# A change to a kernel

A Trainium2 kernel in raw Bass. Each change is traced through the code before it is run; then its result is given, and at the end why.

## The inputs

From the reference program:

~~~python
D_MODEL = 1024
BATCH = 1
SEQ = 512
DEPTH = 1
D_MIX = D_MODEL
D_A = D_MIX // 2
D_B = D_MIX - D_A
CHUNK = 128
H_A = 4
HD_A = D_A // H_A
H_B = 4
HD_B = D_B // H_B
CONV_W = 31
D_FF = 4 * D_MODEL
IN_COLS = 2 * D_A + 2 * D_B
EPS = 1e-6
HEAD_DIM = 64
DSA_HEADS = 8
DIFF_HEADS = 4
DIFF_DIM = 64
IDX_HEADS = 8
IDX_DIM = 64
TOPK_MAX = 256
D_FF_2 = 4 * D_MODEL
ROPE_THETA = 10000.0
Q_BLOCK = 128
NEG = -1e30
DSA_W = DSA_HEADS * HEAD_DIM
DIFF_W = DIFF_HEADS * 2 * DIFF_DIM
MIX_W = DSA_W + DIFF_W
IN_SIZES = (DSA_W, DSA_W, DSA_W,
            IDX_HEADS * IDX_DIM, IDX_DIM, IDX_HEADS,
            DIFF_W, DIFF_W, DIFF_W)
IN_COLS_2 = int(sum(IN_SIZES))
SPLIT_POINTS = tuple(int(v) for v in np.cumsum(IN_SIZES)[:-1])
f32 = jnp.float32
_drawn_inputs = setup_inputs
def setup_inputs(seed=0):
    out = dict(first_inputs(seed))
    for name, value in second_inputs(seed + 1).items():
        if name != "x":
            out[name + "_2"] = value
    return out
def setup_inputs(seed=0):
    import zlib
    import numpy as np
    out = dict(_drawn_inputs(seed))
    spreads = {}
    factors = {'sgu_ln_g': 9.54,
     'sgu_ln_b': 23.607,
     'conv_ln_b': 3.391,
     'g_post_mix_2': 3.989,
     'g_pre_mlp_2': 12.617,
     'g_post_mlp_2': 45.136,
     'g_diff_sub_2': 12.129,
     'lambda_q1_2': 43.528,
     'lambda_k1_2': 200.0,
     'lambda_q2_2': 2.781,
     'sgu_b': 3.059}
    for name, (base, spread) in spreads.items():
        noise = np.random.default_rng([zlib.crc32(name.encode()), seed]).standard_normal(out[name].shape)
        drawn = base * np.exp(spread * noise) if base else spread * noise
        out[name] = __import__('jax').numpy.asarray(drawn.astype(out[name].dtype))
    for name, factor in factors.items():
        out[name] = (out[name] * factor).astype(out[name].dtype)
    return out
~~~

## The kernel

This version passes the check below. Parts that the changes do not touch are left out, as marked.

~~~python
from contextlib import ExitStack
import math
import numpy as np
import concourse.bass as bass
from concourse import mybir
F32 = mybir.dt.float32
F32R = mybir.dt.float32r
ALU = mybir.AluOpType
ACT = mybir.ActivationFunctionType
P = 128
D = 1024
S = 512
KT = D // P
TB = S // P
FF = 4 * D
FT = FF // P
FH = FT // 2
TAPS = 31
PAD = TAPS - 1
POOL_TAPS = 10
HEADS = 8
HD = 64
TOPK = 128
DIFF_HEADS = 4
EPS = 1e-6
NEG = -1e30
TAKEN = -3e38
LAM_INIT = 0.8 - 0.6 * math.exp(0.0)
IDX_SCALE = (8 ** -0.5) * (64 ** -0.5)
ATT_SCALE = 64 ** -0.5
SLOTS = 4
WARM_MIDDLE, WARM_END = 4, 1
POOL_TILES = 2
C_GLU = 0
C_V = C_GLU + 8
C_U = C_V + 4
C_OUT1 = C_U + 4
C_FF1 = C_OUT1 + 8
C_IDXK = C_FF1 + 4 * FH
C_QI = C_IDXK + 1
C_QD = C_QI + 4
C_KD = C_QD + 4
C_VD = C_KD + 4
C_VA = C_VD + 4
C_QA = C_VA + 4
C_KA = C_QA + 4
C_OUT2 = C_KA + 4
C_FF2 = C_OUT2 + 8
CHUNKS = C_FF2 + 4 * FH
# ... lines 50 to 52 left out
E_VD = E_P2 + 13
E_VA = E_VD + 4
E_QA = E_VA + 4
E_OUT2 = E_QA + 8
E_FF2 = E_OUT2 + 16
DIFF_TILES = DIFF_HEADS * TB
TILES = DIFF_TILES + HEADS * TB
FILL_FROM = 21
SPREAD_AT = {11: 0, 12: 1, 19: 2, 21: 3}
HIGH_AT = {18: 0, 19: 1, 20: 2, 22: 3}
OUT2_BANKS = (0, 6, 2, 3)
X1_BANKS = (4, 5, 6, 3)
STEPS_AFTER = (2, 1, 1, 1, 1, 1, 1, 1)
def pieces_at(n):
    if n < FILL_FROM:
        return range(0)
    doubled = (26, 30, 34, 38)
    first = n - FILL_FROM + sum(d < n for d in doubled)
    return range(first, first + 1 + (n in doubled))
def tile_of(n):
    if n < DIFF_TILES:
        return True, n // TB, n % TB
    return False, (n - DIFF_TILES) // TB, n % TB
def score_tile(n):
    return 2 * n if n < DIFF_TILES else DIFF_TILES + n
COLS = {}
# ... lines 79 to 84 left out
NCOLS = _at
ROW_LNG, ROW_LNB, ROW_BS, ROW_LAM = 0, S, 2 * S, 3 * S
NROWS = 3 * S + 4 * HD
def build(nc, a):
    ctx = ExitStack()
    with ctx:
        place = [nc.sbuf_base + (-nc.sbuf_base) % 64]
        def size(shape):
            return 4 * int(np.prod(shape[1:]))
        def at(name, shape, dt, offset):
            return nc.alloc_sbuf_tensor_at(name, shape, dt, offset=offset)
        def sb(name, shape, dt=F32):
            offset = place[0]
            place[0] += size(shape) + (-size(shape)) % 32
            return at(name, shape, dt, offset)
        def sem(name):
            return ctx.enter_context(nc.semaphore(name))
# ... lines 102 to 111 left out
        ident = sb("ident", [P, P])
# ... lines 113 to 115 left out
        inv = sb("inv", [P, 2])
        eps = sb("eps", [P, 1])
# ... lines 118 to 120 left out
        sq = [sb(f"sq{i}", [P, S]) for i in range(2)]
        diag = sb("diag", [P, TB, P])
        sd = sb("sd", [P, 8])
        rn = sb("rn", [P, 8])
        rn1 = sb("rn1", [P, TB])
        fgp = sb("fgp", [P, KT])
        tmp = [sb(f"tmp{i}", [P, S]) for i in range(4)]
        tmb = [sb(f"tmb{i}", [P, S]) for i in range(4)]
        ss2 = tmp[2]
        mvs = sb("mvs", [P, TB, 8])
        stats = sb("stats", [P, TB, 8])
        max8 = sb("max8", [P, 3, 8])
        wnat = sb("wnat", [P, TB, 32])
        soft = sb("soft", [P, 32])
        diff_gain = sb("diff_gain", [P, 1])
        nlam = sb("nlam", [P, 8])
        behind = place[0]
        half = FH // 2 * S * 4
        ug = at("ug", [P, 4, S], F32, uh_at + half)
        vg = at("vg", [P, TB, 512], F32, uh_at + half + 8192)
        conv_a = at("conv_a", [P, 2, S], F32, ul_at + half)
        conv_o = at("conv_o", [P, 2, S], F32, ul_at + half + 4096)
        cm = at("cm", [P, 2, S], F32, ul_at + half + 8192)
        sguw = at("sguw", [P, 4, P], F32, ul_at + half + 12288)
        conv_p = at("conv_p", [P, S], F32, ul_at + half + 14336)
        rows = at("rows", [P, NROWS], F32, behind)
        gpad = at("gpad", [P, 4, PAD + S], F32, behind + 7296)
# ... lines 148 to 152 left out
        va = at("va", [P, TB, 512], F32, ul_at)
# ... lines 154 to 165 left out
        probs = [probs4[:, i] for i in range(4)] + [probs5[:], probs6[:]]
# ... lines 167 to 170 left out
        bank = [ctx.enter_context(nc.psum_tensor(f"bank{i}", [P, S], F32)) for i in range(8)]
        NB = bank[7]
# ... lines 173 to 184 left out
        sums_done, sd_ready, diag_ready, bc_done, bc_used = (
            sem("sums_done"), sem("sd_ready"), sem("diag_ready"), sem("bc_done"), sem("bc_used"))
# ... lines 187 to 190 left out
        dve_chain = sem("dve_chain")
        sig_ready, glu_ready, conv_step = sem("sig_ready"), sem("glu_ready"), sem("conv_step")
        centered, cm_ready, head_sq, silu_ready = (
            sem("centered"), sem("cm_ready"), sem("head_sq"), sem("silu_ready"))
# ... lines 195 to 201 left out
        natural_done, even_out_done = sem("natural_done"), sem("even_out_done")
        gain_ready, second_mean, lam_dots, x3_ready = (
            sem("gain_ready"), sem("second_mean"), sem("lam_dots"), sem("x3_ready"))
        tables_scaled, rope_step, rope_ready = sem("tables_scaled"), sem("rope_step"), sem("rope_ready")
        rope_moved = [sem("rope_moved_even"), sem("rope_moved_odd")]
        ki_ready, ki_moved, wi_transposed, wnat_ready = (
            sem("ki_ready"), sem("ki_moved"), sem("wi_transposed"), sem("wnat_ready"))
        logit_done, relu_out, score_step, top_step = (
            sem("logit_done"), sem("relu_out"), sem("score_step"), sem("top_step"))
        scores_done, shifted, exp_done, probs_ready, turned, pT_ready, pv_done, o_kept = (
            sem("scores_done"), sem("shifted"), sem("exp_done"), sem("probs_ready"), sem("turned"),
            sem("pT_ready"), sem("pv_done"), sem("o_kept"))
        lam_exp = sem("lam_exp")
        ym_gained, y_scaled, y_gained, x4_step = sem("ym_gained"), sem("y_scaled"), sem("y_gained"), sem("x4_step")
        result_step, pool_result, stored = sem("result_step"), sem("pool_result"), sem("stored")
        def col(name, k, n=1):
            return cols[:, COLS[name] + k:COLS[name] + k + n]
        block = ctx.enter_context(nc.Block())
        @block.sync
        def _(sp):
            stream = a["wstream"]
            for k in range(KT):
                for c in {0: (0,), 2: (1,)}.get(k, ()):
                    sp.dma_start(raw[c][:], stream[c]).then_inc(raw_loaded[c], 16)
                sp.dma_start(x[:, k], a["xT"][k]).then_inc(x_loaded[k], 16)
# ... lines 227 to 246 left out
        def _(pool):
            nc.gpsimd.memset(ident[:], 0.0).then_inc(consts_ready, 1)
            nc.gpsimd.memset(mask[:], 0.0).then_inc(consts_ready, 1)
            nc.gpsimd.memset(center[:], -1.0 / P).then_inc(consts_ready, 1)
# ... lines 251 to 257 left out
            nc.gpsimd.memset(ones[:], 1.0).then_inc(consts_ready, 1)
            nc.gpsimd.memset(inv[:, 0:1], 1.0 / D).then_inc(consts_ready, 1)
            nc.gpsimd.memset(inv[:, 1:2], 1.0 / P).then_inc(consts_ready, 1)
            nc.gpsimd.memset(eps[:], EPS).then_inc(consts_ready, 1)
            nc.gpsimd.memset(gpad[:, :, 0:PAD], 0.0).then_inc(consts_ready, 1)
            def high(c):
                nc.gpsimd.tensor_scalar(wh[c][:], raw[c][:], 1.0, 1.0, ALU.mult, ALU.mult).then_inc(high_ready, 1)
            def low(c):
                nc.gpsimd.tensor_tensor(wl[c][:], raw[c][:], wh[c][:].bitcast(F32), ALU.subtract
                                        ).then_inc(split_ready, 1)
# ... lines 268 to 286 left out
            def split_rounds(first, last):
                with pool.Fori(first, last) as i:
                    for c in range(SLOTS):
                        pool.wait_ge(raw_loaded[c], i * 16 + 16)
                        pool.wait_ge(chunk_done, i * SLOTS + (c - SLOTS + 1))
                        pool.sem_inc(slot_open, 1)
                        high(c)
                        pool.wait_ge(high_ready, i * SLOTS + (c + 1))
                        low(c)
            def split_chunk(n):
                pool.wait_ge(raw_loaded[n % SLOTS], 16 * (n // SLOTS + 1))
                pool.wait_ge(chunk_done, n - SLOTS + 1)
                high(n % SLOTS)
                pool.wait_ge(high_ready, n + 1)
                low(n % SLOTS)
            def glu(j):
                pool.wait_ge(sig_ready, j + 1)
                pool.wait_ge(glu_ready, j)
                nc.gpsimd.tensor_tensor(gpad[:, j, PAD:], gpad[:, j, PAD:], tmb[j][:], ALU.mult).then_inc(glu_ready, 1)
            def head_low(h):
                pool.wait_ge(mixb_high, h + 1)
                nc.gpsimd.tensor_tensor(ul[:, 4 + h], tmb[2 + h % 2][:], uh[:, 4 + h].bitcast(F32), ALU.subtract
                                        ).then_inc(mixb_low, 1)
# ... lines 310 to 324 left out
            def v_shift():
                for t in range(TB):
                    pool.wait_ge(v_gained, t + 1)
                    nc.gpsimd.tensor_tensor(vg[:, t], vg[:, t], rows[:, ROW_LNB:ROW_LNB + S], ALU.add
                                            ).then_inc(v_done, 1)
# ... lines 330 to 349 left out
            split_rounds(last_round + 1, C_FF2 // SLOTS + 1)
            pool.wait_ge(bc_used, 13)
            pool.wait_ge(ym_gained, KT)
            pool.wait_ge(y_scaled, 1)
            for k in range(1, KT):
                nc.gpsimd.tensor_tensor(ym[:, k], ym[:, k], rb[:], ALU.mult).then_inc(y_scaled, 1)
            split_rounds(C_FF2 // SLOTS + 1, CHUNKS // SLOTS)
            for n in range(CHUNKS // SLOTS * SLOTS, CHUNKS):
                split_chunk(n)
            pool.wait_ge(bc_used, 15)
            for j in range(POOL_TILES):
                k = KT - POOL_TILES + j
                nc.gpsimd.tensor_tensor(y[:, k], y[:, k], rb[:], ALU.mult).then_inc(pool_result, 1)
                pool.wait_ge(pool_result, 2 * j + 1)
                nc.gpsimd.tensor_tensor(x[:, k], x[:, k], y[:, k], ALU.add).then_inc(pool_result, 1)
        @block.tensor
        def _(pe):
            mm = nc.tensor.matmul
            def three(out, wh_, wl_, mh, ml, start, stop):
                mm(out, wh_, mh, start=start, stop=False)
                mm(out, wh_, ml, start=False, stop=False)
                return mm(out, wl_, mh, start=False, stop=stop)
            def chunk_transposed(s, out, mh, ml, operand=None, tiles0=0, start=True, stop=True, hooks={}):
                for k in range(8):
                    if operand is not None:
                        pe.wait_ge(operand[0], operand[1] + k + 1)
                    ks = slice(k * P, k * P + P)
                    last = three(out, wh[s][:, ks], wl[s][:, ks], mh[:, tiles0 + k], ml[:, tiles0 + k],
                                 start and k == 0, stop and k == 7)
                    if k in hooks:
                        hooks[k]()
                last.then_inc(chunk_done, 1)
            def group_natural(n0, b0, before, between=()):
                for j in range(4):
# ... lines 384 to 399 left out
                    for stage in between[j:j + 1]:
                        stage()
            def several(n0, banks, operand, between=None, evacuated_before=None, lag=0):
                for turn in range(8 + lag * (len(banks) - 1)):
                    for c, b in enumerate(banks):
# ... lines 405 to 409 left out
                        pe.wait_ge(operand[0], operand[1] + k + 1)
                        if n0 + c == 0 and k == 0:
                            pe.wait_ge(half_split, 1)
                        if k == (4 if n0 + c == 0 else 0):
                            pe.wait_ge(split_ready, n0 + c + 1)
                        if k == 0 and evacuated_before is not None:
                            pe.wait_ge(evacuated, evacuated_before + c + 1)
                        last = three(bank[b][:], wh[s][:, ks], wl[s][:, ks], xh[:, k], xl[:, k], k == 0, k == 7)
                        if k == 7:
                            last.then_inc(chunk_done, 1)
                    if between is not None:
                        between(turn)
            def norm_sums(i, src, which, ready, count, src2=None, at=0):
                if i >= 1 and at == 0:
                    pe.wait_ge(bc_used, i)
                pe.wait_ge(ready, count)
                for t in range(TB):
                    last = mm(NB[:, at + t:at + t + 1], src[:, t * P:t * P + P], inv[:, which:which + 1],
                              start=True, stop=True)
                if src2 is not None:
                    for t in range(TB):
                        last = mm(NB[:, 4 + t:5 + t], src2[:, t * P:t * P + P], inv[:, which:which + 1],
                                  start=True, stop=True)
                last.then_inc(sums_done, 1)
            def norm_sums_last(i, count):
                pe.wait_ge(bc_used, i)
                pe.wait_ge(sq_added, count - 1)
                pe.wait_ge(sq_ready, count)
                for t in range(TB):
                    mm(NB[:, t:t + 1], ss[:, t * P:t * P + P], inv[:, 0:1], start=True, stop=False)
                    last = mm(NB[:, t:t + 1], sq[1][:, t * P:t * P + P], inv[:, 0:1], start=False, stop=True)
                last.then_inc(sums_done, 1)
            def norm_spread(i):
                pe.wait_ge(diag_ready, i + 1)
                mm(NB[:], ones[:], diag[:].rearrange("p a b -> p (a b)"), start=True, stop=True).then_inc(bc_done, 1)
            def conv_center(h):
                if h:
                    pe.wait_ge(cm_ready, h)
                pe.wait_ge(conv_step, (h + 1) * TAPS - (POOL_TAPS if h == 3 else 0))
                mm(bank[4][:], center[:], conv_a[:, h % 2], start=True, stop=False)
                if h == 3:
                    pe.wait_ge(conv_pool, POOL_TAPS)
                    mm(bank[4][:], center[:], conv_p[:], start=False, stop=False)
                mm(bank[4][:], center[:], conv_o[:, h % 2], start=False, stop=True).then_inc(centered, 1)
            def mix_tokens(h):
                if h == 0:
# ... lines 456 to 466 left out
            def keep_warm(turns):
                for _ in range(turns):
                    mm(bank[0][:], ones[:], mask[:], start=True, stop=True)
# ... lines 470 to 593 left out
            def project(n, u, operand=None):
                pe.wait_ge(split_ready, n + 1)
                pe.wait_ge(evacuated, E_P2 + u - 3)
                chunk_transposed(n % SLOTS, bank[u % 4][:], xh, xl, operand=operand)
            def logits(i0):
                for i in range(i0, i0 + 4):
                    tb, h = 1 + i // HEADS, i % HEADS
                    N = (tb + 1) * P
# ... lines 602 to 634 left out
            def scores(n):
                diff, h, tb = tile_of(n)
                N = (tb + 1) * P
# ... lines 638 to 645 left out
                for g in ((2 * h, 2 * h + 1) if diff else (h,)):
# ... lines 647 to 650 left out
                    mm(bank[4 + i % 2][:, 0:N], q[r, g // 2, tb * P:tb * P + P], k[r, g // 2, 0:N],
                       start=True, stop=True).then_inc(scores_done, 1)
            def turn(n):
                diff, h, tb = tile_of(n)
                pe.wait_ge(probs_ready, n + 1)
                if n == DIFF_TILES:
                    pe.wait_ge(evacuated, E_OUT2)
                elif n:
                    pe.wait_ge(pT_ready, n if diff else n - 1)
                out = bank[3 if diff or n % 2 else 0]
                for j in range(tb + 1):
                    last = nc.tensor.transpose(out[:, j * P:j * P + P], probs[2 * (n % 3)][:, j * P:j * P + P], ident[:])
                last.then_inc(turned, 1)
            def values(n):
                diff, h, tb = tile_of(n)
                if diff:
                    out, v, cs = bank[1 if h == 3 else 6][:], vd, slice(h * P, h * P + P)
                    if tb == 0 and h == 3:
                        pe.wait_ge(evacuated, E_OUT2)
                    elif tb == 0 and h:
                        pe.wait_ge(o_kept, h)
                else:
                    pair = h // 2
                    out = bank[(6, 1)[pair % 2]][64 * (h % 2):64 * (h % 2) + 64]
                    v, cs = va, slice(h * HD, h * HD + HD)
                    if tb == 0 and h in (0, 2):
                        pe.wait_ge(o_kept, 3 if h == 0 else 4)
                    elif tb == 0 and h % 2 == 0 and h:
                        pe.wait_ge(xl_ready, 3 * KT + 4 + pair - 1)
                pe.wait_ge(pT_ready, n + 1)
                for j in range(tb + 1):
                    last = mm(out[:, tb * P:tb * P + P], v[:, j, cs], pT[n % 2][:, j * P:j * P + P],
                              start=j == 0, stop=j == tb)
                last.then_inc(pv_done, 1)
            def out2_part(o, k, slot, out):
                pe.wait_ge(xl_ready, 3 * KT + (k + 4) % 8 + 1)
                ws = slice(k % 4 * 256 + o % 2 * P, k % 4 * 256 + o % 2 * P + P)
                return three(out[:], wh[slot][:, ws], wl[slot][:, ws], xh[:, k], xl[:, k], k % 4 == 0, k % 4 == 3)
            def out2_piece(piece):
                o, k = divmod(piece, 4)
                n = C_OUT2 + o // 2
                if k == 0:
                    if o % 2 == 0:
                        pe.wait_ge(split_ready, n + 1)
                    if o == 1:
                        pe.wait_ge(bc_used, 12)
                    if o >= 2:
                        pe.wait_ge(evacuated, E_OUT2 + o - 1)
# ... lines 699 to 701 left out
            def step(n):
                if n + 2 <= DIFF_TILES:
                    scores(n + 2)
                if DIFF_TILES < n + 3 < TILES:
                    scores(n + 3)
                for piece in pieces_at(n):
                    out2_piece(piece)
                if 0 <= n < TILES:
                    turn(n)
                if n >= 1:
                    values(n - 1)
                if n % 4 == 1 and 1 <= n // 4 <= DIFF_HEADS:
                    h = n // 4 - 1
                    norm_sums(8 + h, sq[h % 2], 1, head_sq, 5 + h, at=4 * (h % 2))
                if n in SPREAD_AT:
                    h = SPREAD_AT[n]
                    pe.wait_ge(bc_used, 8 + h)
                    norm_spread(8 + h)
            step(-2)
            step(-1)
            n = 0
            for c, steps in enumerate(STEPS_AFTER):
                pe.wait_ge(split_ready, C_QA + c + 1)
                pe.wait_ge(evacuated, E_QA + max(c - 2, 0))
                chunk_transposed((C_QA + c) % SLOTS, bank[c % 3][:], xh, xl)
                for _ in range(steps):
# ... lines 728 to 760 left out
        def _(act):
            A = nc.scalar.activation
            act.dma_start(cols[:], a["cols"]).then_inc(cols_loaded, 16)
            act.wait_ge(consts_ready, 11)
            A(soft[:, 0:1], eps[:], ACT.Sqrt).then_inc(table_loaded, 1)
            def norm_sd(i):
                act.wait_ge(sums_done, i + 1 if i < 7 else i)
                A(sd[:, 0:TB], NB[:, 0:TB], ACT.Sqrt, bias=eps[:]).then_inc(sd_ready, 1)
            def norm_rb(i, out, first=None):
                act.wait_ge(bc_done, i + 1)
                if first is not None:
                    act.wait_ge(*first)
                A(out[:], NB[:], ACT.Copy).then_inc(bc_used, 1)
            squares = [0]
            def square(src, scale=1.0):
                i = squares[0]
                if i >= 2:
                    act.wait_ge(sq_added, i - 1)
                A(sq[i % 2][:], src, ACT.Square, scale=scale).then_inc(sq_ready, 1)
                squares[0] += 1
            act.wait_ge(cols_loaded, 16)
# ... lines 782 to 797 left out
            def sigmoid(j):
                act.wait_ge(evacuated, 2 * j + 2)
                A(tmb[j][:], tmp[j][:], ACT.Sigmoid).then_inc(sig_ready, 1)
            def head_in(h):
                act.wait_ge(centered, h + 1)
                if h >= 2:
                    act.wait_ge(bc_used, h)
                    act.wait_ge(sums_done, h)
                A(sq[h % 2][:], bank[4][:], ACT.Square).then_inc(head_sq, 1)
                A(cm[:, h % 2], bank[4][:], ACT.Copy).then_inc(cm_ready, 1)
            def head_out(h):
                act.wait_ge(bc_used, h + 2)
                if h >= 2:
                    act.wait_ge(mixb_low, h - 1)
                else:
                    act.wait_ge(glu_ready, h + 3)
                out = bank[4] if h == 3 else tmb[2 + h % 2]
                A(out[:], tmp[2 + h % 2][:], ACT.Silu, scale=col("conv_g", h), bias=col("conv_lb", h)
                  ).then_inc(silu_ready, 1)
                act.wait_ge(silu_ready, h + 1)
                A(uh[:, 4 + h], out[:], ACT.Copy).then_inc(mixb_high, 1)
            def u_gelu(j):
                act.wait_ge(evacuated, E_U + j + 1)
                A(ug[:, j], tmp[j % 2][:], ACT.Gelu).then_inc(u_ready, 1)
            def v_gelu(t):
                if t < 3:
                    act.wait_ge(natural_done, t + 1)
                else:
                    act.wait_ge(chunk_done, C_V + 4)
                A(vg[:, t], bank[t][:], ACT.Gelu, scale=rn1[:, t:t + 1]).then_inc(evacuated, 1)
            def a_high(h):
                act.wait_ge(mix_used, h + 1)
                A(uh[:, h], bank[h][:], ACT.Copy).then_inc(mixa_high, 1)
# ... lines 831 to 840 left out
            for t in range(TB):
                A(vg[:, t], vg[:, t], ACT.Identity, scale=mvs[:, t, 3:4], bias=mvs[:, t, 4:5]).then_inc(v_normed, 1)
            u_gelu(0)
            u_gelu(1)
# ... lines 845 to 849 left out
            for h in range(4):
                a_high(h)
            A(soft[:, 0:1], eps[:], ACT.Sqrt).then_inc(table_loaded, 1)
            head_in(2)
            norm_sd(3)
            head_out(2)
            A(soft[:, 0:1], eps[:], ACT.Sqrt).then_inc(table_loaded, 1)
            head_in(3)
            norm_sd(4)
            head_out(3)
            A(soft[:, 0:1], eps[:], ACT.Sqrt).then_inc(table_loaded, 1)
            for k in range(KT):
                act.wait_ge(x1_ready, k + 1)
# ... lines 863 to 870 left out
            def hidden(e0, u0):
                for h in range(2):
                    with act.Fori(0, FH // 4) as r:
                        for c in range(4):
                            act.wait_ge(evacuated, r * 4 + (e0 + h * FH + c + 1))
                            if u0 or h:
                                act.wait_ge(ul_ready, r * 4 + (u0 + h * FH + c - 3))
                            A(tmb[c][:], tmp[c][:], ACT.Square).then_inc(square_ready, 1)
                            A(uh[:, bass.ds(r * 4 + c, 1), :].rearrange("p a n -> p (a n)"), tmp[c][:], ACT.Square
                              ).then_inc(uh_ready, 1)
# ... lines 881 to 888 left out
            act.wait_ge(second_mean, 1)
            A(sd[:, 4:8], rn[:, 4:8], ACT.Sqrt, bias=eps[:]).then_inc(sd_ready, 1)
            act.wait_ge(lam_dots, 2)
            A(nlam[:, 2:4], nlam[:, 0:2], ACT.Exp).then_inc(lam_exp, 1)
            norm_rb(6, rb)
            norm_rb(7, rb2)
            def move_rope(g, dst, m):
                act.wait_ge(rope_ready, g + 1)
                for hh in range(4):
                    for part in range(2):
                        p0 = 64 * (hh % 2) + 32 * part
                        act.dma_start(dst[p0:p0 + 32, 2 * m + hh // 2], ropey[32 * hh:32 * hh + 32, g % 2, part]
                                      ).then_inc(rope_moved[g % 2], 16)
# ... lines 902 to 909 left out
            def relu(i0):
                for i in range(i0, i0 + 4):
                    N = (2 + i // HEADS) * P
                    act.wait_ge(logit_done, i + 1)
                    if i >= 4:
                        act.wait_ge(score_step, i - 3)
                    else:
                        act.wait_ge(sq_added, 4 * KT)
                    A(relus[i % 4][:, 0:N], bank[4 + i % 4][:, 0:N], ACT.Relu).then_inc(relu_out, 1)
            def natural(dst, n0, before):
                for t in range(TB):
                    if t < 3:
                        act.wait_ge(natural_done, before + t + 1)
                    else:
                        act.wait_ge(chunk_done, n0 + 4)
                    A(dst[:, t], bank[(1 + t) % 4][:], ACT.Copy, scale=rn1[:, t:t + 1]).then_inc(evacuated, 1)
            relu(0)
            move_rope(2, qd, 0)
            relu(4)
            relu(8)
            move_rope(3, qd, 1)
            relu(12)
            relu(16)
            move_rope(4, kd, 0)
            relu(20)
            move_rope(5, kd, 1)
            natural(vd, C_VD, 3)
            natural(va, C_VA, 6)
            def exp(n):
                diff, h, tb = tile_of(n)
                N = (tb + 1) * P
                for e in range(2 if diff else 1):
                    slot = 2 * (n % 3) + e
                    act.wait_ge(shifted, score_tile(n) + e + 1)
                    A(probs[slot][:, 0:N], probs[slot][:, 0:N], ACT.Exp, scale=-1.0, bias=soft[:, slot:slot + 1],
                      accum_out=soft[:, 8 + slot:9 + slot]).then_inc(exp_done, 1)
            def keep_turned(n):
                diff, h, tb = tile_of(n)
                N = (tb + 1) * P
                act.wait_ge(turned, n + 1)
                if n >= 2:
                    act.wait_ge(pv_done, n - 1)
                else:
                    act.wait_ge(score_step, 24)
                A(pT[n % 2][:, 0:N], bank[3 if diff or n % 2 else 0][:, 0:N], ACT.Copy).then_inc(pT_ready, 1)
            def keep_output(h):
                act.wait_ge(pv_done, 4 * (h + 1))
                if h == 0:
                    act.wait_ge(ki_moved, 64)
                    act.wait_ge(rope_ready, 6)
                if h >= 2:
                    act.wait_ge(sums_done, 6 + h)
                A(kept[h][:], bank[1 if h == 3 else 6][:], ACT.Copy).then_inc(o_kept, 1)
                act.wait_ge(o_kept, h + 1)
                A(sq[h % 2][:], kept[h][:], ACT.Square).then_inc(head_sq, 1)
            def step(n):
                if 0 <= n < TILES:
# ... lines 967 to 969 left out
                for piece in pieces_at(n):
                    o, k = divmod(piece, 4)
                    if k == 3:
                        if o % 2:
                            act.wait_ge(chunk_done, C_OUT2 + o // 2 + 1)
                        else:
                            act.wait_ge(even_out_done, o // 2 + 1)
                        A(ym[:, o], bank[(2, 7)[o % 2]][:], ACT.Copy).then_inc(evacuated, 1)
                if n % 4 == 0 and 1 <= n // 4 <= DIFF_HEADS:
                    keep_output(n // 4 - 1)
                if n in (9, 17):
                    act.wait_ge(sums_done, n // 8 * 2 + 7)
                    A(sd[:, 0:8], NB[:, 0:8], ACT.Sqrt, bias=eps[:]).then_inc(sd_ready, 1)
                if n in HIGH_AT:
                    h = HIGH_AT[n]
                    act.wait_ge(chunk_done, C_OUT2)
                    act.wait_ge(bc_used, 9 + h)
                    A(xh[:, 4 + h], kept[h][:], ACT.Copy).then_inc(xh_ready, 1)
                if n > DIFF_TILES and n % 8 == 0:
                    pair = (n - DIFF_TILES) // 8 - 1
                    act.wait_ge(pv_done, n)
                    A(xh[:, pair], bank[(6, 1)[pair % 2]][:], ACT.Copy).then_inc(xh_ready, 1)
            step(-2)
            step(-1)
            n = 0
# ... lines 995 to 1007 left out
            for k in range(KT):
                act.wait_ge(evacuated, E_OUT2 + 8 + k + 1)
                if k == 0:
                    act.wait_ge(sums_done, 11)
                square(ym[:, k])
                if k == KT - 1:
# ... lines 1014 to 1032 left out
        def _(dve):
            V = nc.vector
            chain = [0]
            def link(ins):
                chain[0] += 1
                ins.then_inc(dve_chain, 1)
                dve.wait_ge(dve_chain, chain[0])
            def mul(out, p, q):
                return V.tensor_tensor(out, p, q, ALU.mult)
            squares = [0]
            lows = [0]
            def add_square(acc, first):
                i = squares[0]
                dve.wait_ge(sq_ready, i + 1)
                if first:
                    V.tensor_copy(acc[:], sq[i % 2][:]).then_inc(sq_added, 1)
                else:
                    dve.wait_ge(sq_added, i)
                    V.tensor_tensor(acc[:], acc[:], sq[i % 2][:], ALU.add).then_inc(sq_added, 1)
                squares[0] += 1
            def low_part(k, src, gain):
                dve.wait_ge(xh_ready, lows[0] + 1)
                V.scalar_tensor_tensor(out=xl[:, k], in0=src, scalar=gain, in1=xh[:, k].bitcast(F32),
                                       op0=ALU.mult, op1=ALU.subtract).then_inc(xl_ready, 1)
                lows[0] += 1
            def low_of(k, src):
                dve.wait_ge(xh_ready, lows[0] + 1)
                V.tensor_tensor(xl[:, k], src, xh[:, k].bitcast(F32), ALU.subtract).then_inc(xl_ready, 1)
                lows[0] += 1
            def spread(i, r):
                if i:
                    dve.wait_ge(bc_done, i)
                V.tensor_tensor(diag[:], ident[:].unsqueeze(1).to_broadcast([P, TB, P]),
                                r.unsqueeze(2).to_broadcast([P, TB, P]), ALU.mult).then_inc(diag_ready, 1)
            def norm_diag(i, keep=None, last_squares=False):
                dve.wait_ge(sd_ready, i + 1 if i < 8 else i - 1)
                if i:
                    dve.wait_ge(diag_ready, i)
                if last_squares:
                    squares[0] += 1
                    V.reciprocal(rn[:, 0:TB], sd[:, 0:TB]).then_inc(sq_added, 1)
                    dve.wait_ge(sq_added, squares[0])
                else:
# ... lines 1076 to 1096 left out
            def value(j):
                dve.wait_ge(chunk_done, C_GLU + 2 * j + 1)
                mul(gpad[:, j, PAD:], bank[(2 * j) % 4][:], rb[:]).then_inc(evacuated, 1)
            def gate(j):
                dve.wait_ge(chunk_done, C_GLU + 2 * j + 2)
                mul(tmp[j][:], bank[(2 * j + 1) % 4][:], rb[:]).then_inc(evacuated, 1)
            def glu(j):
                dve.wait_ge(sig_ready, j + 1)
                mul(gpad[:, j, PAD:], gpad[:, j, PAD:], tmb[j][:]).then_inc(glu_ready, 1)
            steps = [0]
            DVE_TAPS = [(j, t) for j in range(4) for t in range(POOL_TAPS if j == 3 else 0, TAPS)]
# ... lines 1108 to 1129 left out
            def u_scale(j):
                dve.wait_ge(chunk_done, C_U + j + 1)
                dve.wait_ge(evacuated, E_U)
                if j >= 2:
                    dve.wait_ge(u_ready, j - 1)
                else:
                    dve.wait_ge(sig_ready, 4)
                mul(tmp[j % 2][:], bank[j % 4][:], rb[:]).then_inc(evacuated, 1)
            def head_scale(h):
                dve.wait_ge(bc_done, h + 2)
                if h >= 2:
                    dve.wait_ge(silu_ready, h - 1)
                mul(tmp[2 + h % 2][:], cm[:, h % 2], NB[:]).then_inc(bc_used, 1)
            def head_low(h):
                dve.wait_ge(mixb_high, h + 1)
                dve.wait_ge(mixb_low, h)
                V.tensor_tensor(ul[:, 4 + h], bank[4][:], uh[:, 4 + h].bitcast(F32), ALU.subtract
                                ).then_inc(mixb_low, 1)
            def v_moments(t):
                dve.wait_ge(evacuated, E_V + t + 1)
                link(V.bn_stats(stats[:, t, 0:6], vg[:, t]))
                V.bn_aggr(mvs[:, t, 0:2], stats[:, t, 0:6]).then_inc(v_stats, 1)
            def v_factors():
                dve.wait_ge(v_std, 1)
                link(V.reciprocal(mvs[:, :, 3:4], mvs[:, :, 2:3]))
                link(mul(mvs[:, :, 5:6], mvs[:, :, 0:1], mvs[:, :, 3:4]))
                V.tensor_scalar(mvs[:, :, 4:5], mvs[:, :, 5:6], -1.0, None, ALU.mult).then_inc(v_factor, 1)
            def v_gain(t):
                dve.wait_ge(v_normed, t + 1)
                mul(vg[:, t], vg[:, t], rows[:, ROW_LNG:ROW_LNG + S]).then_inc(v_gained, 1)
            def gated(h):
                dve.wait_ge(mixed, h + 1)
                dve.wait_ge(u_ready, h + 1)
                mul(bank[h][:], bank[h][:], ug[:, h]).then_inc(mix_used, 1)
            def gated_low(h):
                dve.wait_ge(mixa_high, h + 1)
                V.tensor_tensor(ul[:, h], bank[h][:], uh[:, h].bitcast(F32), ALU.subtract).then_inc(mixa_low, 1)
            def out1_first(k):
                if k % 2:
                    dve.wait_ge(chunk_done, C_OUT1 + k // 2 + 1)
                else:
                    dve.wait_ge(first_even_done, k // 2 + 1)
                V.tensor_tensor(x[:, k], bank[k % 4][:], x[:, k], ALU.add).then_inc(evacuated, 1)
            def out1_heads(k):
                if k == 1:
                    dve.wait_ge(chunk_done, C_OUT1 + 5)
                elif k == 7:
                    dve.wait_ge(chunk_done, C_OUT1 + 7)
                else:
                    dve.wait_ge(part_done, k + 1 - (k > 1))
                dve.wait_ge(evacuated, E_OUT1 + KT)
                V.tensor_tensor(x[:, k], bank[k % 4][:], x[:, k], ALU.add).then_inc(evacuated, 1)
            def out1_last(k):
                if k == 7:
                    dve.wait_ge(chunk_done, C_OUT1 + 8)
                else:
                    dve.wait_ge(part_done, 6 + k + 1)
                if k == 0:
                    dve.wait_ge(evacuated, E_OUT1 + 2 * KT)
                out = x1_bank[k % 4][:]
                V.tensor_tensor(out, out, x[:, k], ALU.add).then_inc(x1_ready, 1)
# ... lines 1191 to 1268 left out
            def x1_low(k):
                dve.wait_ge(x1_kept, k + 1)
                low_part(k, x1_bank[k % 4][:], col("norm2", k))
            def x1_square(k):
                i = squares[0]
                dve.wait_ge(sq_ready, i + 1)
                if k == 0:
                    V.tensor_copy(NB[:], sq[i % 2][:]).then_inc(sq_added, 1)
                else:
                    dve.wait_ge(sq_added, i)
                    V.tensor_tensor(NB[:] if k < KT - 1 else ss[:], sq[i % 2][:], NB[:], ALU.add).then_inc(sq_added, 1)
                squares[0] += 1
# ... lines 1281 to 1289 left out
            def hidden(h, e0, u0, up0):
                with dve.Fori(0, FH // 4) as r:
                    for c in range(4):
                        dve.wait_ge(chunk_done, r * 4 + (up0 + c + 1))
                        if u0 or h:
                            dve.wait_ge(uh_ready, r * 4 + (u0 + h * FH + c - 3))
                        V.scalar_tensor_tensor(out=tmp[c][:], in0=bank[c][:], scalar=0.0, in1=rb[:], op0=ALU.max,
                                               op1=ALU.mult).then_inc(evacuated, 1)
                        dve.wait_ge(uh_ready, r * 4 + (u0 + h * FH + c + 1))
                        V.tensor_tensor(ul[:, bass.ds(r * 4 + c, 1), :].rearrange("p a n -> p (a n)"), tmb[c][:],
                                        uh[:, bass.ds(r * 4 + c, 1), :].rearrange("p a n -> p (a n)").bitcast(F32),
                                        ALU.subtract).then_inc(ul_ready, 1)
            def down_loop(dn0, acc, add):
                with dve.Fori(0, 4) as r:
                    for o in range(2):
                        dve.wait_ge(chunk_done, r * 4 + (dn0 + 2 * o + 2))
                        dst = acc[:, bass.ds(r * 2 + o, 1), :].rearrange("p a n -> p (a n)")
                        if add:
                            V.tensor_tensor(dst, bank[4 + o][:], dst, ALU.add).then_inc(down_out, 1)
                        else:
                            V.tensor_copy(dst, bank[4 + o][:]).then_inc(down_out, 1)
            def down_tile(k, dn0, acc, done0):
                dve.wait_ge(chunk_done, dn0 + 2 * k + 2)
                dve.wait_ge(down_out, done0)
                V.tensor_tensor(acc[:, k], bank[4 + k % 2][:], acc[:, k], ALU.add).then_inc(down_out, 1)
# ... lines 1315 to 1360 left out
            def rope_first(g, n, first):
                dve.wait_ge(chunk_done, n + 1)
                if g:
                    dve.wait_ge(rope_ready, g)
                else:
                    dve.wait_ge(ki_ready, 1)
                mul(tmp[0][:], first[:], cosr[:]).then_inc(rope_step, 1)
                mul(tmb[3][:], first[:], sinr[:]).then_inc(evacuated, 1)
            def rope_second(g, n, second):
                dve.wait_ge(chunk_done, n + 2)
                mul(tmp[1][:], second[:], sinr[:]).then_inc(rope_step, 1)
                mul(tmp[2][:], second[:], cosr[:]).then_inc(evacuated, 1)
            def rope_join(g, out0):
                if g >= 2:
                    dve.wait_ge(rope_moved[g % 2], 128 * (g // 2))
                dve.wait_ge(rope_step, 3 * g + 2)
                V.tensor_tensor(ropey[:, g % 2, 0], tmp[0][:], tmp[1][:], ALU.subtract).then_inc(rope_step, 1)
                dve.wait_ge(evacuated, out0 + 2)
                dve.wait_ge(rope_step, 3 * g + 3)
                V.tensor_tensor(ropey[:, g % 2, 1], tmp[2][:], tmb[3][:], ALU.add).then_inc(rope_ready, 1)
            def early_rope(g):
                rope_first(g, C_QI + 2 * g, bank[(2 * g + 1) % 4])
                rope_second(g, C_QI + 2 * g, bank[(2 * g + 2) % 4])
                rope_join(g, E_P2 + 1 + 2 * g)
            def index_scores(i0):
                for i in range(i0, i0 + 4):
                    tb, h = 1 + i // HEADS, i % HEADS
                    N = (tb + 1) * P
# ... lines 1389 to 1402 left out
            def top(rounds):
                for _ in range(rounds):
                    for q in range(3):
                        N = (q + 2) * P
# ... lines 1407 to 1409 left out
                    for q in range(3):
                        N = (q + 2) * P
# ... lines 1412 to 1415 left out
            def x3_scale(k0):
                if k0 == 0:
                    dve.wait_ge(bc_used, 8)
                for k in (k0, k0 + 1):
                    V.scalar_tensor_tensor(out=x[:, k], in0=x[:, k], scalar=col("final", k), in1=rb2[:],
                                           op0=ALU.mult, op1=ALU.mult).then_inc(x3_ready, 1)
            early_rope(0)
            early_rope(1)
# ... lines 1424 to 1438 left out
            top(TOPK // 8 - 1 - 4)
            dve.wait_ge(lam_exp, 1)
            link(V.tensor_tensor(nlam[:, 4:5], nlam[:, 3:4], nlam[:, 2:3], ALU.subtract))
            link(V.tensor_scalar(nlam[:, 5:6], nlam[:, 4:5], -LAM_INIT, None, ALU.add))
            dve.wait_ge(x3_ready, KT)
            def shift(n):
                diff, h, tb = tile_of(n)
                N = (tb + 1) * P
# ... lines 1447 to 1449 left out
                for e in range(2 if diff else 1):
# ... lines 1451 to 1453 left out
                    V.tensor_tensor_reduce(out=probs[slot][:, 0:N], in0=bank[4 + i % 2][:, 0:N], in1=m,
                                           scale=-ATT_SCALE, scalar=3e38, op0=ALU.add, op1=ALU.min,
                                           accum_out=soft[:, slot:slot + 1]).then_inc(shifted, 1)
            def normalise(n):
                diff, h, tb = tile_of(n)
                N = (tb + 1) * P
                slot = 2 * (n % 3)
                f = 16 + 4 * (n % 3)
                p = probs[slot][:, 0:N]
                if n >= 3:
                    dve.wait_ge(probs_ready, n - 2)
                if diff:
                    dve.wait_ge(exp_done, score_tile(n) + 2)
                    link(V.reciprocal(soft[:, f:f + 2], soft[:, 8 + slot:10 + slot]))
                    mul(soft[:, f + 2:f + 3], soft[:, f + 1:f + 2], nlam[:, 5:6]).then_inc(dve_chain, 1)
                    chain[0] += 1
                    link(V.tensor_scalar(p, p, soft[:, f:f + 1], None, ALU.mult))
                    V.scalar_tensor_tensor(out=p, in0=probs[slot + 1][:, 0:N], scalar=soft[:, f + 2:f + 3],
                                           in1=p, op0=ALU.mult, op1=ALU.add).then_inc(probs_ready, 1)
                else:
                    dve.wait_ge(exp_done, score_tile(n) + 1)
                    link(V.reciprocal(soft[:, f:f + 1], soft[:, 8 + slot:9 + slot]))
                    V.tensor_scalar(p, p, soft[:, f:f + 1], None, ALU.mult).then_inc(probs_ready, 1)
            def step(n):
                if 0 <= n < TILES:
                    normalise(n)
                if n + 2 < TILES:
                    shift(n + 2)
                if n in (10, 18):
                    b = n // 8 - 1
                    dve.wait_ge(sd_ready, 9 + b)
                    link(V.reciprocal(rn[:, 0:8], sd[:, 0:8]))
                    spread(8 + 2 * b, rn[:, 0:4])
                if n in SPREAD_AT:
                    h = SPREAD_AT[n]
                    dve.wait_ge(bc_done, 9 + h)
                    V.scalar_tensor_tensor(out=kept[h][:], in0=kept[h][:], scalar=diff_gain[:], in1=NB[:],
                                           op0=ALU.mult, op1=ALU.mult).then_inc(bc_used, 1)
                    if h % 2 == 0:
                        spread(9 + h, rn[:, 4:8])
# ... lines 1494 to 1502 left out
            for c, steps in enumerate(STEPS_AFTER):
# ... lines 1504 to 1516 left out
                if c == 6:
                    dve.wait_ge(top_step, marks[0])
                    for tb in range(1, TB):
                        N = (tb + 1) * P
# ... lines 1521 to 1537 left out
            dve.wait_ge(ym_gained, 1)
            mul(ym[:, 0], ym[:, 0], NB[:]).then_inc(y_scaled, 1)
            for k in range(KT):
                dve.wait_ge(y_scaled, k + 1)
# ... lines 1542 to 1548 left out
            norm_diag(13)
            dve.wait_ge(bc_used, 14)
            hidden(0, E_FF2, 2 * FH, C_FF2)
            down_loop(C_FF2 + FH, y, False)
# ... lines 1553 to 1560 left out
            for k in range(0, KT - POOL_TILES, 2):
                if k == 2:
                    dve.wait_ge(bc_used, 15)
                for j in (k, k + 1):
                    mul(y[:, j], y[:, j], rb[:] if k else NB[:]).then_inc(result_step, 1)
                for j in (k, k + 1):
                    dve.wait_ge(result_step, k + j + 1)
                    V.tensor_tensor(x[:, j], x[:, j], y[:, j], ALU.add).then_inc(result_step, 1)
def kernel(**inputs):
# ... lines 1570 to 1573 left out
    def columns(v):
        return np.reshape(v, (-1, P)).T
    def tiles(w, n):
        k, m = w.shape
        return w.reshape(k // P, P, m // n, n).transpose(2, 1, 0, 3).reshape(m // n, P, -1)
    def natural(w):
        return w.reshape(4, 2, P, 512).transpose(0, 2, 1, 3).reshape(4, P, 1024)
    def halves(w):
        return w.reshape(D, 2, 4, 2, 32).transpose(0, 1, 3, 2, 4).reshape(D, 512)
    def down(w):
        return w.reshape(2, 2, 8, P, 8, P).transpose(0, 4, 1, 3, 2, 5).reshape(2, 16, P, 1024)
    def feed_forward(w_up, w_down):
        up, dn = tiles(w_up, P).reshape(2, FH, P, 1024), down(w_down)
        return [up[0], dn[0], up[1], dn[1]]
# ... lines 1588 to 1591 left out
    at = np.cumsum([0, 512, 512, 512, 512, 64, 8, 512, 512, 512])
# ... lines 1593 to 1609 left out
    arrays = {
# ... lines 1611 to 1615 left out
        "cos": np.tile(np.cos(angle), (4, 1)),
        "sin": np.tile(np.sin(angle), (4, 1)),
# ... lines 1618 to 1621 left out
    a = {n: nc.dram_tensor(n, v.shape, mybir.dt.from_np(v.dtype), kind="ExternalInput").ap()
         for n, v in arrays.items()}
    a["out"] = nc.dram_tensor("out", (KT, P, S), F32, kind="ExternalOutput").ap()
# ... lines 1625 to 1628 left out
~~~

## The check

Each version is built for the chip and then run in the instruction-level simulator with its race detector on. The run must end, and the outputs must be finite and agree with the reference within bounds. A version can fail by a data race, a semaphore race, a deadlock, NaN or inf, wrong values, a read of memory that it has not written, or a refusal by the build. The simulator fills memory that was never written with NaN and refuses most reads of bytes that still belong to an earlier tile. The race detector takes semaphore waits and drains, with what follows from them, as order. Queue order serves between TensorE's matmuls and transposes, except in the row-tile case below; on another engine it does not order a compute instruction's write after an earlier compute instruction's read, whatever the distance. It also counts as data races, when nothing orders them, two engines on one PSUM bank and 32-partition quadrant, reads included; two matmuls from different row tiles of one tiling mode into one bank and quadrant; and two Pool instructions in which different Q7 cores both read or both write the same 16 partitions, the cores being counted from each operand's start partition. A wait on an engine's compute instruction covers its earlier compute instructions. Most reads of SBUF or PSUM bytes last written under another tensor's name are refused, padding included.

## Change 1, to the kernel above

~~~diff
--- before.py
+++ after.py
@@ -132,6 +132,8 @@
         max8 = sb("max8", [P, 3, 8])
         wnat = sb("wnat", [P, TB, 32])
         soft = sb("soft", [P, 32])
+        sums0 = sb("sums0", [P, DIFF_TILES])
+        scaled_eps = sb("scaled_eps", [P, DIFF_TILES])
         diff_gain = sb("diff_gain", [P, 1])
         nlam = sb("nlam", [P, 8])
         behind = place[0]
@@ -211,7 +213,7 @@
         scores_done, shifted, exp_done, probs_ready, turned, pT_ready, pv_done, o_kept = (
             sem("scores_done"), sem("shifted"), sem("exp_done"), sem("probs_ready"), sem("turned"),
             sem("pT_ready"), sem("pv_done"), sem("o_kept"))
-        lam_exp = sem("lam_exp")
+        lam_exp, eps_scaled = sem("lam_exp"), sem("eps_scaled")
         ym_gained, y_scaled, y_gained, x4_step = sem("ym_gained"), sem("y_scaled"), sem("y_gained"), sem("x4_step")
         result_step, pool_result, stored = sem("result_step"), sem("pool_result"), sem("stored")
         def col(name, k, n=1):
@@ -419,12 +421,12 @@
                             last.then_inc(chunk_done, 1)
                     if between is not None:
                         between(turn)
-            def norm_sums(i, src, which, ready, count, src2=None, at=0):
-                if i >= 1 and at == 0:
+            def norm_sums(i, src, which, ready, count, src2=None):
+                if i >= 1:
                     pe.wait_ge(bc_used, i)
                 pe.wait_ge(ready, count)
                 for t in range(TB):
-                    last = mm(NB[:, at + t:at + t + 1], src[:, t * P:t * P + P], inv[:, which:which + 1],
+                    last = mm(NB[:, t:t + 1], src[:, t * P:t * P + P], inv[:, which:which + 1],
                               start=True, stop=True)
                 if src2 is not None:
                     for t in range(TB):
@@ -438,6 +440,17 @@
                 for t in range(TB):
                     mm(NB[:, t:t + 1], ss[:, t * P:t * P + P], inv[:, 0:1], start=True, stop=False)
                     last = mm(NB[:, t:t + 1], sq[1][:, t * P:t * P + P], inv[:, 0:1], start=False, stop=True)
+                last.then_inc(sums_done, 1)
+            def head_sums(h):
+                at = 4 * (h % 2)
+                if at == 0:
+                    pe.wait_ge(bc_used, 8 + h)
+                pe.wait_ge(head_sq, 5 + h)
+                pe.wait_ge(eps_scaled, h + 1)
+                mm(NB[:, at:at + TB], ident[:], scaled_eps[:, TB * h:TB * h + TB], start=True, stop=False)
+                for t in range(TB):
+                    last = mm(NB[:, at + t:at + t + 1], sq[h % 2][:, t * P:t * P + P], inv[:, 1:2],
+                              start=False, stop=t == TB - 1)
                 last.then_inc(sums_done, 1)
             def norm_spread(i):
                 pe.wait_ge(diag_ready, i + 1)
@@ -712,7 +725,7 @@
                     values(n - 1)
                 if n % 4 == 1 and 1 <= n // 4 <= DIFF_HEADS:
                     h = n // 4 - 1
-                    norm_sums(8 + h, sq[h % 2], 1, head_sq, 5 + h, at=4 * (h % 2))
+                    head_sums(h)
                 if n in SPREAD_AT:
                     h = SPREAD_AT[n]
                     pe.wait_ge(bc_used, 8 + h)
@@ -934,15 +947,15 @@
             relu(20)
             move_rope(5, kd, 1)
             natural(vd, C_VD, 3)
-            natural(va, C_VA, 6)
             def exp(n):
                 diff, h, tb = tile_of(n)
                 N = (tb + 1) * P
                 for e in range(2 if diff else 1):
                     slot = 2 * (n % 3) + e
                     act.wait_ge(shifted, score_tile(n) + e + 1)
+                    total = sums0[:, n:n + 1] if diff and e == 0 else soft[:, 8 + slot:9 + slot]
                     A(probs[slot][:, 0:N], probs[slot][:, 0:N], ACT.Exp, scale=-1.0, bias=soft[:, slot:slot + 1],
-                      accum_out=soft[:, 8 + slot:9 + slot]).then_inc(exp_done, 1)
+                      accum_out=total).then_inc(exp_done, 1)
             def keep_turned(n):
                 diff, h, tb = tile_of(n)
                 N = (tb + 1) * P
@@ -979,7 +992,7 @@
                     keep_output(n // 4 - 1)
                 if n in (9, 17):
                     act.wait_ge(sums_done, n // 8 * 2 + 7)
-                    A(sd[:, 0:8], NB[:, 0:8], ACT.Sqrt, bias=eps[:]).then_inc(sd_ready, 1)
+                    A(sd[:, 0:8], NB[:, 0:8], ACT.Sqrt).then_inc(sd_ready, 1)
                 if n in HIGH_AT:
                     h = HIGH_AT[n]
                     act.wait_ge(chunk_done, C_OUT2)
@@ -1464,12 +1477,16 @@
                     dve.wait_ge(probs_ready, n - 2)
                 if diff:
                     dve.wait_ge(exp_done, score_tile(n) + 2)
-                    link(V.reciprocal(soft[:, f:f + 2], soft[:, 8 + slot:10 + slot]))
-                    mul(soft[:, f + 2:f + 3], soft[:, f + 1:f + 2], nlam[:, 5:6]).then_inc(dve_chain, 1)
-                    chain[0] += 1
-                    link(V.tensor_scalar(p, p, soft[:, f:f + 1], None, ALU.mult))
-                    V.scalar_tensor_tensor(out=p, in0=probs[slot + 1][:, 0:N], scalar=soft[:, f + 2:f + 3],
+                    total = sums0[:, n:n + 1]
+                    link(V.reciprocal(soft[:, f:f + 1], soft[:, 9 + slot:10 + slot]))
+                    link(V.scalar_tensor_tensor(out=soft[:, f + 1:f + 2], in0=total, scalar=nlam[:, 5:6],
+                                                in1=soft[:, f:f + 1], op0=ALU.mult, op1=ALU.mult))
+                    V.scalar_tensor_tensor(out=p, in0=probs[slot + 1][:, 0:N], scalar=soft[:, f + 1:f + 2],
                                            in1=p, op0=ALU.mult, op1=ALU.add).then_inc(probs_ready, 1)
+                    if tb == TB - 1:
+                        totals = sums0[:, n - 3:n + 1]
+                        V.scalar_tensor_tensor(out=scaled_eps[:, n - 3:n + 1], in0=totals, scalar=EPS, in1=totals,
+                                               op0=ALU.mult, op1=ALU.mult).then_inc(eps_scaled, 1)
                 else:
                     dve.wait_ge(exp_done, score_tile(n) + 1)
                     link(V.reciprocal(soft[:, f:f + 1], soft[:, 8 + slot:9 + slot]))
~~~

### Trace

1. The hunks in order.
 - Allocation: `sums0` and `scaled_eps`, each [128, 16] F32 (64 bytes per partition), are placed before `diff_gain`, so `behind` moves up by 128 bytes.
 - Semaphores: `eps_scaled` is added.
 - PE `norm_sums`: `at` is dropped.
 - PE `head_sums(h)`: new; touches NB (bank 7) columns 0:4 or 4:8, `ident`, `scaled_eps`, `sq`, `inv`, `bc_used`, `head_sq`, `eps_scaled`, `sums_done`.
 - PE `step`: calls `head_sums(h)`.
 - ACT: `natural(va, C_VA, 6)` is deleted; `exp` sends the first sum to `sums0`.
 - ACT `step`: the Sqrt at n = 9, 17 loses `bias=eps[:]`.
 - DVE `normalise`: new factor chain, plus a write of `scaled_eps`.

2. Allocation. Growth is 128 bytes per partition. `rows` and `gpad` start from `behind` and follow it. The remaining layout lines are left out, and growth is small, so no sum is formed.

3. `head_sums` on PSUM. Does the first matmul destroy the other head's sums? For h = 0 it writes NB[:, 0:4] with `start=True`; for h = 1 it writes NB[:, 4:8] with `start=True`. The Trainium skill's PSUM page says that a first matmul clears the written-bits of the bank and not the data, so columns 0:4 from h = 0 stay readable. Nothing accumulates onto 0:4 after that. Within one head, the identity product sets the bits of its four columns on all quadrants, and the four `start=False` matmuls add one column each. The output shape [128, 4] fits `ident` [128, 128] as stationary and [128, 4] as moving. This closes.

4. Waits of `head_sums`. The old `norm_sums(8 + h, ..., at=4*(h%2))` waited on `bc_used` ≥ 8 + h when `at == 0`, and on `head_sq` ≥ 5 + h. Both are retained. The new wait asks `eps_scaled` ≥ h + 1. For h = 0 the call sits in PE step 5; `eps_scaled` rises in `normalise(3)`. PE turn(3), which follows `probs_ready` 4, is issued in PE step 3, so the DVE can be there. For h = 3 the call is at step 17 and the increment is in `normalise(15)`. No cycle is formed.

5. The arithmetic. Before, p = e0/S0 + (nlam/S1)·e1. Now factor f holds 1/S1, f+1 holds S0·nlam/S1, and p = e0 + f+1·e1, which is S0 times the old p. The head's normalisation then sees squares scaled by S0². Does the epsilon match? `scaled_eps` is (S0·EPS)·S0 = EPS·S0², placed per query partition and per token tile at column 4h + tb. The identity product puts it at NB[q, tb], where `inv` 1/128 sums of squares of query q also land. Sqrt without bias gives S0·sqrt(mean + EPS), so the scale cancels.

6. The `soft` and `sums0` accesses. In `exp`, e = 0 writes `sums0[:, n]` and e = 1 writes `soft[:, 9 + slot]`, since slot there is one higher and the index is 8 + slot. In `normalise`, `soft[:, 9 + slot]` with slot = 2·(n % 3) is the same column. The wait `exp_done` ≥ `score_tile(n) + 2` covers both and ACT's earlier ones. `totals = sums0[:, n - 3:n + 1]` at n = 3 is columns 0:4, all written by then. The reciprocal and the factor are linked, so the final product reads f+1 after a wait. The reuse of f at n + 3 stands behind `dve.wait_ge(probs_ready, n - 2)`. The p operand is read and written in place by one instruction, and the removed pre-multiply is no longer needed. All operands are F32 SBUF on the Vector engine.

7. The deleted `natural(va, C_VA, 6)`. Is there another writer of `va` or another source of its increments? `natural` is the routine that does `A(dst[:, t], bank[(1 + t) % 4][:], ACT.Copy, scale=rn1[:, t:t + 1]).then_inc(evacuated, 1)` for t = 0..3. It therefore gives four increments of `evacuated` and the whole of `va`. The diff adds no other call. The constants still count it: `E_VA = E_VD + 4`, `E_QA = E_VA + 4`. In the version that passed, the four between E_VA and E_QA were these, the counterpart of `natural(vd, C_VD, 3)` for E_VD.

8. Following the count. PE, after `step(-2)` and `step(-1)`, runs the loop over `STEPS_AFTER`. At c = 0 it executes `pe.wait_ge(split_ready, C_QA + 1)` and then `pe.wait_ge(evacuated, E_QA + max(c - 2, 0))`, that is E_QA = E_VA + 4. Everything counted before the V groups gives E_VD, and `natural(vd, ...)` brings E_VD + 4 = E_VA. The value stops at E_VA, four below the wait.

9. Could later evacuations fill the gap? The next in the numbering are the eight of the QA and KA chunks (`E_OUT2 = E_QA + 8`). They empty results of `chunk_transposed((C_QA + c) % SLOTS, ...)`, which PE issues only after the wait of step 8. The out-projection evacuations in ACT `step` wait on `chunk_done` ≥ C_OUT2 + … or `even_out_done`, and their pieces begin at n = 21 (`FILL_FROM`). All need PE beyond the same wait. The ACT and DVE lines of these loops are partly left out, but the diff does not alter them, and any increment of theirs that the passing count had is already in the constants.

10. What the other engines do meanwhile. ACT runs on to `exp(0)` and `exp(1)`, fed by `scores(0)` and `scores(1)` in banks 4 and 5. DVE can normalise tile 0, but `turn(0)` belongs to PE step 0, which comes after the stuck wait. ACT then stands at `turned` ≥ 1 or earlier, DVE at a chunk or score that PE has not issued. Pool fills its slots until `chunk_done` stops. Nothing raises `evacuated`.

11. Is `va` read unwritten before that? `values(n)` uses `va` only for n ≥ 16, called at PE step 17, beyond the stuck wait. The read is never reached. Do the banks that hold the V-attention products get overwritten early? `bank[c % 3]` is written only after the wait, and `turn` uses bank 3 after it. No race comes first.

12. Weighing. The scaled-epsilon rework of the differential heads holds together in data, order and arithmetic. The removal of the `va` evacuation leaves `evacuated` four short of `E_QA` on every schedule, and PE waits for ever. The unwritten `va` lies behind it. The forecast is a deadlock.

Verdict before the run: it deadlocks (chance of passing: 2 in 100).

### Result

The version deadlocked.

~~~text
DeadlockException: Deadlock detected!
simulate(): machine quiescent with 47 timeline(s) still parked — deadlock:
  core 0 I-2924: parked on SemWait { wait: SyncWait { sync_type: semaphore, id: 141, ant_name: Some("evacuated"), wait_mode: sem_ge_imm, wait_value: Some(85), wait_reg: None }, receive_overhead_ns: 29 }
  core 0 I-2941: parked on Devic
~~~

## Trying a fix

Steps 7 to 9 already found this. The printed wait on `evacuated` for 85 is likely the one at `E_QA`, four above what ACT supplies without `natural(va, C_VA, 6)`; the message is cut at its second entry. The call must return there, since `va` also needs its data.

~~~diff
--- before.py
+++ after.py
@@ -948,4 +948,5 @@
             move_rope(5, kd, 1)
             natural(vd, C_VD, 3)
+            natural(va, C_VA, 6)
             def exp(n):
                 diff, h, tb = tile_of(n)
~~~

The restored call gives `evacuated` its four missing increments and writes `va` before `values(16)` needs it, in the order that passed before. The scaled factors, `sums0` and `scaled_eps` stay. What the deadlock could have hidden is a fault in `head_sums`, where four columns are opened by one product and closed one by one, or in the accesses to `sums0` and `scaled_eps`. Both look sound, so a pass is likely. Chance of passing: 91 in 100.

The patched version passed the check.

The run confirms that the restored call ends the deadlock and that the rest of change 1 passes with it; the patched version was not run on a chip. The patch cures the fault and gives up only the deletion. Two phrases are wrong: "what ACT supplies", since DVE also raises `evacuated`, as in `value`, and "closed one by one", since `stop=t == TB - 1` closes at the last column alone. Naming the wait was a guess at left-out lines, marked likely.

## Why change 1 failed

The rule comes from the code: a wait for increments that nobody issues never passes. Before the change, `natural(va, C_VA, 6)` issued the four that `E_QA` counts, and filled `va` before its readers. A chip would hang too; the Trainium skill's page on hangs lists unsatisfiable semaphore waits as a usual cause (not run).

The trace in hindsight. The forecast was right, and by the real cause. Steps 7 and 8 decided it, and both hold.

Recounted from the printed increments, E_P2 is likely 64, its defining line being left out: 8 (GLU), 4 (V), 4 (U), 16 (`out1_first`, `out1_heads`) and 32 (`hidden`). That makes E_QA 85, and the count stops at 81.

Step 10 on what ACT and DVE do meanwhile rests partly on left-out lines of their loops, as does the claim in step 9 about their unseen increments. The message confirms the stop but lists only part of the parked instructions.

The patched version keeps the scaled-epsilon rework and passes, which settles steps 2 to 6 as far as the check goes. Step 11's unwritten `va` is absent there, since the call is restored.

To carry over. When a change deletes a call that raises a semaphore, such as one that evacuates PSUM, count the increments that go with it and compare them with the fixed totals that later waits use, such as `E_QA` here.
